# A change to a kernel

A Trainium2 kernel in raw Bass. Each change is traced through the code before it is run; then its result is given, and at the end why.

## The inputs

From the reference program:

~~~python
D_MODEL = 1024
BATCH = 1
SEQ = 512
DEPTH = 1
CONV_WIDTH = D_MODEL
CONV_TAPS = 3
POOL_WIDTH = D_MODEL
POOL_WINDOWS = (2, 4, 8, 16)
N_POOL_GROUPS = len(POOL_WINDOWS)
POOL_GROUP = POOL_WIDTH // N_POOL_GROUPS
N_BRANCHES = 2
IN_COLS = 3 * CONV_WIDTH + POOL_WIDTH + N_BRANCHES * D_MODEL
PEER_HEADS = 8
N_KEYS = 128
N_EXPERTS = N_KEYS * N_KEYS
PEER_TOPK = 16
QUERY_DIM = 256
HALF_QUERY = QUERY_DIM // 2
TOKEN_CHUNK = 128
EPS = 1e-6
kernel_name = "hybrid_shortconv_pool_peer_block"
_drawn_inputs = setup_inputs
def setup_inputs(seed: int = 0) -> dict:
    key = jax.random.key(seed)
    ks = jax.random.split(key, 18)
    f32 = jnp.float32
    L, D = DEPTH, D_MODEL
    nrm = lambda k, shape, sc: (jax.random.normal(k, shape, f32) * sc)
    return {
        "x": jax.random.normal(ks[0], (BATCH, SEQ, D), f32),
        "norm_mix_g": 1.0 + nrm(ks[1], (L, D), 0.02),
        "w_in": nrm(ks[2], (L, D, IN_COLS), D ** -0.5),
        "conv_w": nrm(ks[3], (L, CONV_TAPS, CONV_WIDTH), CONV_TAPS ** -0.5),
        "w_conv_out": nrm(ks[4], (L, CONV_WIDTH, D), CONV_WIDTH ** -0.5),
        "pool_w": nrm(ks[5], (L, N_POOL_GROUPS, POOL_GROUP, POOL_GROUP), POOL_GROUP ** -0.5),
        "pool_scale": 1.0 + nrm(ks[6], (L, POOL_WIDTH), 0.02),
        "w_pool_out": nrm(ks[7], (L, POOL_WIDTH, D), POOL_WIDTH ** -0.5),
        "w_out": nrm(ks[8], (L, D, D), D ** -0.5),
        "norm_ffn_g": 1.0 + nrm(ks[9], (L, D), 0.02),
        "w_query": nrm(ks[10], (L, D, PEER_HEADS * QUERY_DIM), D ** -0.5),
        "sub_keys": nrm(ks[11], (L, PEER_HEADS, 2, N_KEYS, HALF_QUERY), HALF_QUERY ** -0.5),
        "expert_u": nrm(ks[12], (L, N_EXPERTS, D), D ** -0.5),
        "expert_v": nrm(ks[13], (L, N_EXPERTS, D), 0.5),
        "norm_final_g": 1.0 + nrm(ks[14], (D,), 0.02),
    }
def setup_inputs(seed=0):
    import zlib
    import numpy as np
    out = dict(_drawn_inputs(seed))
    spreads = {}
    factors = {}
    for name, (base, spread) in spreads.items():
        noise = np.random.default_rng([zlib.crc32(name.encode()), seed]).standard_normal(out[name].shape)
        drawn = base * np.exp(spread * noise) if base else spread * noise
        out[name] = __import__('jax').numpy.asarray(drawn.astype(out[name].dtype))
    for name, factor in factors.items():
        out[name] = (out[name] * factor).astype(out[name].dtype)
    return out
~~~

## The kernel

This version passes the check below. Parts that the changes do not touch are left out, as marked.

~~~python
from contextlib import ExitStack
import numpy as np
import concourse.bass as bass
import concourse.mybir as mybir
F32, F32R, U32 = mybir.dt.float32, mybir.dt.float32r, mybir.dt.uint32
BF16 = mybir.dt.bfloat16
ALU, ACT, AX = mybir.AluOpType, mybir.ActivationFunctionType, mybir.AxisListType
P = 128
T = 512
D = 1024
NB = D // P
TAPS = 3
WINDOWS = (2, 4, 8, 16)
PAD = max(WINDOWS)
HEADS = 8
TOPK = 16
KEYS = 128
HALVES = 2 * HEADS
CHUNKS = T // P
UNITS = CHUNKS * HEADS
EPS = 1e-6
X_PARTS = 4
SLOTS = 4
LOWEST = -3.4028234663852886e38
N_IN, N_POOL = 4 * NB, len(WINDOWS)
AT_POOL = N_IN
AT_GATE = AT_POOL + N_POOL
AT_OUT = AT_GATE + 4 * NB
AT_QUERY = AT_OUT + NB
AT_U = AT_QUERY + HALVES
AT_V = AT_U + KEYS
N_TILES = AT_V + KEYS
GT = P
DT = T - GT
DENSE = slice(GT, T)
PAIRS = HEADS * TOPK
ROW_SLOTS = 4
TOP_A, LOW_B = 4, 4
WIDE = TOP_A * TOPK
CANDS = WIDE + (TOPK - TOP_A) * LOW_B
TOPK_STEPS = UNITS // 2 - 3
ONEHOT_AT = TOPK_STEPS + 2
ROUND = 2
TOKENS_PER_ROUND = 64
ROUNDS = DT // TOKENS_PER_ROUND
PLAIN_AT = ONEHOT_AT + ROUND * ROUNDS
U_STEPS = KEYS // SLOTS
TOKENS_PER_GROUP = 4
GROUPS_PER_ROUND = TOKENS_PER_ROUND // TOKENS_PER_GROUP
ACT_GROUPS = GROUPS_PER_ROUND * 3 // 4
ROWS_ONEHOT = 2 * 8
ROWS_OF_ROUND = (1, 2) * SLOTS
ROWS_PLAIN = ROWS_ONEHOT + ROUNDS * sum(ROWS_OF_ROUND)
KEPT_STEPS = 5
assert U_STEPS - KEPT_STEPS == PLAIN_AT and KEPT_STEPS == 5
PIECE = 32
N_PIECES = DT // PIECE
USES_GATE = NB
USES_OUT = USES_GATE + NB
USES_QUERY = USES_OUT + NB // SLOTS
USES_U = USES_QUERY + HALVES // SLOTS
USES_V = USES_U + U_STEPS
COL_G_MIX, COL_G_FFN, COL_G_FIN, COL_SCALE, COL_CONV = 0, 8, 16, 24, 32
COL_INV = COL_CONV + TAPS * NB
N_PARAMS = COL_INV + PAD
def ds(i, n=1):
    return bass.ds(i, n)
class MemoryMap:
    def __init__(self, nc, at):
        self.nc, self.at = nc, at
# ... lines 71 to 76 left out
    def __init__(self, engine, sem):
        self.engine, self.sem, self.count, self.base = engine, sem, 0, 0
    def enter(self, i, per_pass):
        self.start, self.per_pass, self.count = self.base + self.count, per_pass, 0
        self.base = i * per_pass + self.start
    def leave(self, passes):
        assert self.count == self.per_pass, (self.count, self.per_pass)
        self.base, self.count = self.start + passes * self.per_pass, 0
    def did(self, instruction):
        instruction.then_inc(self.sem, 1)
        self.count += 1
    def wait(self):
        self.engine.wait_ge(self.sem, self.base + self.count)
    def hold(self, carrier):
        self.wait()
        self.engine.sem_inc(carrier, 1)
def build(nc, x_t, params_d, w_in_d, pool_d, gate_d, w_out_d, query_d, keys_d, u_d, v_d, u_rows, out_d,
          act_dram, g_dram):
    ctx = ExitStack()
    with ctx:
        fixed = MemoryMap(nc, (nc.sbuf_base + 31) // 32 * 32)
        h_t = fixed("h_t", [P, NB, T])
        w_raw = fixed("w_raw", [P, SLOTS, D])
        w_hi = fixed("w_hi", [P, SLOTS, D], F32R)
        w_lo = fixed("w_lo", [P, SLOTS, D], F32R)
        xn_at = fixed.at
        xn_hi = fixed("xn_hi", [P, NB, T], F32R)
        xn_lo = fixed("xn_lo", [P, NB, T], F32R)
        scratch = fixed("scratch", [P, 2, T])
        row_stat = fixed("row_stat", [P, T])
        stat = fixed("stat", [P, 5, CHUNKS])
        warm = fixed("warm", [P, 3])
        ones = fixed("ones", [P, P])
        ident = fixed("ident", [P, P])
        ident_r = fixed("ident_r", [P, P], F32R)
        iota_key = fixed("iota_key", [P, KEYS])
        iota_place = fixed("iota_place", [P, TOPK, TOPK], BF16)
        params = fixed("params", [P, N_PARAMS])
# ... lines 115 to 138 left out
        rest = MemoryMap(nc, peer.at)
# ... lines 140 to 143 left out
        best = rest("best", [P, CHUNKS, HEADS, TOPK])
        e1 = rest("e1", [P, CHUNKS, HEADS, TOPK])
        e2 = rest("e2", [P, CHUNKS, HEADS, TOPK])
        denom = rest("denom", [P, CHUNKS, HEADS])
        expert = rest("expert", [P, 2 * PAIRS + ROW_SLOTS], U32)
        row_index = rest("row_index", [P, ROW_SLOTS], U32)
        rows = rest("rows", [P, ROW_SLOTS, D])
        x_tok = rest("x_tok", [P, D])
        after_topk = MemoryMap(nc, rest.at)
        out_tok = after_topk("out_tok", [P, D])
        dots = after_topk("dots", [P, PAIRS])
        kept = after_topk("kept", [P, 2, SLOTS, DT])
        top_v = rest("top_v", [P, 2, 2, TOPK])
# ... lines 157 to 171 left out
        assert g_build.at <= peer.at
        v_part = MemoryMap(nc, fixed.at)
        act_in = v_part("act_in", [P, SLOTS, DT])
        g_in = [region(f"g_in{k}", [P, N_PIECES, SLOTS, PIECE])
                for k, region in enumerate((v_part, MemoryMap(nc, xn_at)))]
        a_f = v_part("a_f", [P, 2, DT])
        a_hi = v_part("a_hi", [P, SLOTS, DT], F32R)
        a_lo = v_part("a_lo", [P, SLOTS, DT], F32R)
# ... lines 180 to 186 left out
                return kept[:, k - 2, b, :]
            return act_out[:, b, :]
        squares = MemoryMap(nc, xn_at)("squares", [P, NB, T])
        out_sb = MemoryMap(nc, fixed.at)("out_sb", [P, NB, T])
        bank = [ctx.enter_context(nc.psum_tensor(f"bank{b}", [P, T], F32)) for b in range(8)]
        def sem(name):
            return ctx.enter_context(nc.semaphore(name))
# ... lines 194 to 199 left out
        job_done = sem("job_done")
        bank_free = [sem(f"bank_free{b}") for b in range(SLOTS)]
        consts = sem("consts")
        squared = sem("squared")
        added = sem("added")
        summed = sem("summed")
# ... lines 206 to 227 left out
        g_loaded = sem("g_loaded")
        af_ready, ah_ready, al_ready = sem("af_ready"), sem("ah_ready"), sem("al_ready")
        acc_done = sem("acc_done")
        h2_ready, out_ready, out_stored = sem("h2_ready"), sem("out_ready"), sem("out_stored")
        ident_ready = sem("ident_ready")
        x_turned, x_tok_ready = sem("x_turned"), sem("x_tok_ready")
        rows_loaded = [sem(f"rows_loaded{k}") for k in range(ROW_SLOTS)]
        wait_carried = sem("wait_carried")
        rows_used = sem("rows_used")
        dots_gelu = sem("dots_gelu")
        tok_done = sem("tok_done")
        var_ready, root_ready = sem("var_ready"), sem("root_ready")
        diag_ready = sem("diag_ready")
        spread = sem("spread")
# ... lines 242 to 246 left out
        def _(sp):
            def load_raw(source, k, n, slot):
                if not isinstance(n, int) or n >= SLOTS:
                    sp.wait_ge(lo_done, n - SLOTS + 1)
                sp.dma_start(w_raw[:, slot, :], source[ds(k), :, :].rearrange("o p d -> (o p) d")
                             ).then_inc(raw_loaded[slot], 16)
            def load_all(source, first, count, start=0):
                with sp.Fori(start // SLOTS, count // SLOTS) as i:
                    for b in range(SLOTS):
                        load_raw(source, SLOTS * i + b, SLOTS * i + (first + b), b)
            for k in range(X_PARTS):
                blocks = slice(k * NB // X_PARTS, (k + 1) * NB // X_PARTS)
                sp.dma_start(h_t[:, blocks, :], x_t[:, blocks, :]).then_inc(x_loaded[k], 16)
            sp.dma_start(params[:], params_d).then_inc(params_loaded, 16)
            for b in range(SLOTS):
                load_raw(w_in_d, b, b, b)
            load_all(w_in_d, 0, N_IN, start=SLOTS)
            load_all(pool_d, AT_POOL, N_POOL)
            load_all(gate_d, AT_GATE, 4 * NB)
            load_all(w_out_d, AT_OUT, NB)
            for k in range(HALVES):
                if k == 2 * SLOTS:
                    sp.wait_ge(job_done, AT_QUERY)
                    sp.dma_start(keys_t[:], keys_d).then_inc(keys_loaded, 16)
                load_raw(query_d, k, AT_QUERY + k, k % SLOTS)
            load_all(u_d, AT_U, KEYS)
            for k in range(2):
                sp.wait_ge(g_stored[k], 16 * N_PIECES // 2)
            def load_v_group(g, parity):
                if isinstance(g, int):
                    e2 = SLOTS * (g - KEPT_STEPS) % KEYS
                else:
                    e2 = SLOTS * (g - KEPT_STEPS)
                for b in range(SLOTS):
                    load_raw(v_d, e2 + b, SLOTS * g + (AT_V + b), b)
                    if not isinstance(g, int) or g >= KEPT_STEPS:
                        sp.wait_ge(af_ready, b + 1 if isinstance(g, int) and g == KEPT_STEPS else
                                   SLOTS * g + (b - SLOTS + 1))
                        sp.wait_ge(act_stored[b], 16 * g + (16 - 16 * KEPT_STEPS))
                        sp.dma_start(act_in[:, b, :],
                                     act_dram[ds(e2 + b), :, :].rearrange("o p t -> (o p) t")
                                     ).then_inc(act_loaded[b], 16)
                    if b == 0:
                        if not isinstance(g, int) or g >= 2:
                            sp.wait_ge(af_ready, SLOTS * g - SLOTS)
                        elif g == 1:
                            sp.wait_ge(job_done, AT_V)
                        sp.dma_start(g_in[parity][:], g_dram[:, :, ds(e2, SLOTS), :]).then_inc(g_loaded, 16)
            for g in range(KEPT_STEPS + 1):
                load_v_group(g, g % 2)
            with sp.Fori((KEPT_STEPS + 1) // 2, U_STEPS // 2) as i:
                for k in range(2):
                    load_v_group(2 * i + k, k)
            for j in range(NB):
                sp.wait_ge(out_ready, j + 1)
                sp.dma_start(out_d[:, j, :], out_sb[:, j, :]).then_inc(out_stored, 16)
            sp.wait_ge(out_stored, 16 * NB)
        @block.gpsimd
        def _(pool):
            pool.memset(ones[:], 1.0).then_inc(consts, 1)
            pool.memset(z_pad[:, 0:TAPS - 1], 0.0).then_inc(consts, 1)
            pool.memset(p_pad[:, 0:PAD], 0.0).then_inc(consts, 1)
            pool.memset(ident[:], 0.0).then_inc(consts, 1)
            pool.iota(iota_place[:], pattern=[[1, TOPK], [0, TOPK]], base=0, channel_multiplier=0,
                      allow_small_or_imprecise_dtypes=True).then_inc(consts, 1)
            pool.iota(iota_key[:], pattern=[[1, KEYS]], base=0, channel_multiplier=0,
                      allow_small_or_imprecise_dtypes=True).then_inc(consts, 1)
            pool.wait_ge(consts, 6)
            pool.affine_select(out=ident[:], in_=ident[:], compare_op=ALU.not_equal, fill=1.0, base=0,
                               pattern=[[-1, P]], channel_multiplier=1).then_inc(consts, 1)
            def gather(table, r, slot):
                pool.wait_ge(rows_used, r + 1)
                pool.sem_inc(wait_carried, 1)
                pool.indirect_dma_start(out=rows[:, slot, :], out_offset=None,
                                        in_=table.rearrange("a p d -> (a p) d"),
                                        in_offset=bass.IndirectOffsetOnAxis(ap=row_index[:, slot:slot + 1], axis=0)
                                        ).then_inc(rows_loaded[slot], 16)
            for table, at in ((u_rows, 0), (v_d, PAIRS)):
                with pool.Fori(0, PAIRS // ROW_SLOTS) as g:
                    for slot in range(ROW_SLOTS):
                        gather(table, ROW_SLOTS * g + (at + slot), slot)
        @block.scalar
        def _(act):
            def load_root_table(count):
                act.activation(warm[:, count - 1:count], ones[:, 0:1], ACT.Sqrt).then_inc(warmed, 1)
            def root(count):
                act.wait_ge(var_ready, count)
                act.activation(stat[:, 1, :], stat[:, 0, :], ACT.Sqrt).then_inc(root_ready, 1)
            def split_weight(n, slot, times):
                act.wait_ge(raw_loaded[slot], 16 * times)
                if not isinstance(n, int) or n >= SLOTS:
                    act.wait_ge(job_done, n - SLOTS + 1)
                act.activation(w_hi[:, slot, :], w_raw[:, slot, :], ACT.Copy).then_inc(hi_done, 1)
# ... lines 340 to 474 left out
            act.wait_ge(shifted, 1)
            act.activation(best[:], best[:], ACT.Exp).then_inc(exp_ready, 1)
            for b in range(SLOTS // 2, SLOTS):
                gelu_tile(TOPK_STEPS, b)
            for b in range(SLOTS // 2):
                gelu_tile(TOPK_STEPS + 1, b)
            for k, turned_to in enumerate((e1_t, e2_t, gate_t)):
                act.wait_ge(turned, k + 1)
                act.activation(turned_to[:], bank[4 + k][:, 0:DT], ACT.Copy).then_inc(turned_copied, 1)
            act.sem_inc(g_copied, SLOTS)
            act.wait_ge(turned_copied, 1)
            for b in range(SLOTS // 2, SLOTS):
                gelu_tile(TOPK_STEPS + 1, b)
# ... lines 488 to 495 left out
            def split_a(m, b):
                act.wait_ge(af_ready, m + 1)
                act.activation(a_hi[:, b, :], a_f[:, b % 2, :], ACT.Copy).then_inc(ah_ready, 1)
            for b in range(SLOTS):
                gelu_tile(U_STEPS - 1, b)
                split_a(b, b)
            def v_group(g):
                for b in range(SLOTS):
                    split_weight(SLOTS * g + (AT_V + b), b, g + (AT_V // SLOTS + 1))
                    split_a(SLOTS * g + b, b)
            v_group(1)
            act.wait_ge(rows_used, ROW_SLOTS + PAIRS)
            act.activation(dots[:], dots[:], ACT.Gelu).then_inc(dots_gelu, 1)
            with act.Fori(2, U_STEPS) as g:
                v_group(g)
            load_root_table(3)
            for j in range(NB):
                act.wait_ge(h2_ready, j + 1)
                act.activation(squares[:, j, :], h_t[:, j, :], ACT.Square).then_inc(squared, 1)
            root(3)
        @block.tensor
        def _(pe):
            def k_block(tensor, slot, k):
                return tensor[:, slot, k * P:(k + 1) * P]
            def tile_product(n, b, uses, act_hi, act_lo, parts=None, base=0, tokens=slice(0, T)):
                pe.wait_ge(lo_done, n + 1)
                pe.wait_ge(bank_free[b], uses)
                for k in range(NB):
                    if parts is not None:
# ... lines 525 to 531 left out
            def sum_squares(to, source, j):
                for c in range(CHUNKS):
                    last = pe.matmul(bank[to][:, c * NB + j:c * NB + j + 1], source[:, c * P:(c + 1) * P],
                                     ones[:, 0:1], start=True, stop=True)
                last.then_inc(summed, 1)
            def spread_inverse(to, count):
                pe.wait_ge(diag_ready, count)
                pe.matmul(bank[to][:], ones[:], row_stat[:], start=True, stop=True).then_inc(spread, 1)
# ... lines 540 to 596 left out
            def u_tile(step, b):
                tile_product(SLOTS * step + (AT_U + b), b, step + (USES_U + 1), xn_hi, xn_lo, tokens=DENSE)
# ... lines 599 to 605 left out
            for k, tensor in enumerate((e1, e2, best)):
                for c in range(1, CHUNKS):
                    last = pe.transpose(bank[4 + k][:, (c - 1) * P:c * P],
                                        tensor[:, c, :, :].rearrange("p h r -> p (h r)"), ident[:])
                last.then_inc(turned, 1)
            for b in range(SLOTS // 2, SLOTS):
                u_tile(ONEHOT_AT - 1, b)
            pe.sem_inc(onehots_used, SLOTS)
            with pe.Fori(0, ROUNDS) as s:
                for b in range(ROUND * SLOTS):
                    u_tile(ROUND * s + (ONEHOT_AT + b // SLOTS), b % SLOTS)
                    for q in (2 * b, 2 * b + 1):
# ... lines 618 to 621 left out
                        for t in range(TOKENS_PER_GROUP):
                            last = pe.matmul(bank[4 + q % SLOTS][:, t * KEYS:(t + 1) * KEYS],
                                             oh1[:, q % SLOTS, t, :], oh2[:, q % SLOTS, t, :],
                                             start=True, stop=True)
                        last.then_inc(onehots_used, 1)
            with pe.Fori(PLAIN_AT, U_STEPS) as step:
                for b in range(SLOTS):
                    u_tile(step, b)
            def v_tile(g, b, first=False, final=False):
                pe.wait_ge(lo_done, SLOTS * g + (AT_V + b + 1))
                pe.wait_ge(al_ready, SLOTS * g + (b + 1))
                for j in range(NB):
                    if first and j < SLOTS:
                        pe.wait_ge(bank_free[j], USES_V + 1)
                    hi, lo = k_block(w_hi, b, j), k_block(w_lo, b, j)
                    out = bank[j][:, DENSE]
                    pe.matmul(out, hi, a_hi[:, b, :], start=first, stop=False)
                    pe.matmul(out, hi, a_lo[:, b, :], start=False, stop=False)
                    last = pe.matmul(out, lo, a_hi[:, b, :], start=False, stop=final)
                last.then_inc(job_done, 1)
            pe.wait_ge(g_copied, SLOTS + DT // TOKENS_PER_GROUP)
            for b in range(SLOTS):
                v_tile(0, b, first=b == 0)
            with pe.Fori(1, U_STEPS - 1) as g:
                for b in range(SLOTS):
                    v_tile(g, b)
            for b in range(SLOTS):
                v_tile(U_STEPS - 1, b, final=b == SLOTS - 1)
            pe.wait_ge(tok_done, 1)
            for j in range(NB):
                pe.transpose(bank[j][:, 0:GT], out_tok[:, j * P:(j + 1) * P], ident[:]).then_inc(acc_done, 1)
            for j in range(NB // 2):
                pe.wait_ge(added, 1 + j + 1)
                sum_squares(0, squares[:, 2 * j, :], j)
            spread_inverse(1, 3)
        @block.vector
        def _(dve):
            chain = Chain(dve, dve_step)
            norms = [0]
            def split_weight(n, slot):
                dve.wait_ge(hi_done, n + 1)
                dve.tensor_tensor(w_lo[:, slot, :], w_raw[:, slot, :], w_hi[:, slot, :].bitcast(F32),
                                  ALU.subtract).then_inc(lo_done, 1)
            def inverse_rms(sums, columns):
                norms[0] += 1
                var, rt, y, t, total = (stat[:, k, :] for k in range(5))
# ... lines 668 to 813 left out
            def u_split(step, b):
                dve.wait_ge(act_ready, SLOTS * step + (b + 1))
                dve.sem_inc(bank_free[b], 1)
                split_weight(SLOTS * step + (AT_U + SLOTS + b), b)
# ... lines 818 to 904 left out
            retrieve(HEADS - 1, 0, lambda b: u_split(TOPK_STEPS - 2, b))
            chain.wait()
            flat = lambda tensor: tensor[:, 0, :, :].rearrange("p h r -> p (h r)")
            for k in range(2):
                chain.did(dve.scalar_tensor_tensor(expert[:, k * PAIRS:(k + 1) * PAIRS], flat(e2), float(KEYS),
                                                   flat(e1), ALU.mult, ALU.add))
            chain.wait()
            chain.did(dve.tensor_copy(expert[:, 2 * PAIRS:], expert[:, 0:ROW_SLOTS]))
            chain.did(dve.tensor_copy(row_index[:], expert[:, 0:ROW_SLOTS]))
            chain.wait()
            dve.sem_inc(rows_used, ROW_SLOTS)
            retrieve(HEADS - 1, 2, lambda b: u_split(TOPK_STEPS - 1, b))
            chain.wait()
            over_ranks = lambda tensor: tensor[:].unsqueeze(3).broadcast_to([P, CHUNKS, HEADS, TOPK])
            chain.did(dve.tensor_copy(denom[:].unsqueeze(3), best[:, :, :, 0:1]))
            chain.wait()
            dve.tensor_tensor(best[:], best[:], over_ranks(denom), ALU.subtract).then_inc(shifted, 1)
            def use_row(r, slot, times, use):
                dve.wait_ge(rows_loaded[slot], 16 * times)
                dve.tensor_copy(row_index[:, slot:slot + 1], expert[:, ds(r + ROW_SLOTS)])
                use(r, slot).then_inc(rows_used, 1)
            def dot(r, slot):
                return dve.scalar_tensor_tensor(rows[:, slot, :], rows[:, slot, :], 1.0, x_tok[:], ALU.mult, ALU.mult,
                                                accum_out=dots[:, ds(r)])
            def u_dots(s, per_pass, at, first, count):
                for k in range(first, first + count):
                    use_row(per_pass * s + (at + k), k % ROW_SLOTS,
                            per_pass // ROW_SLOTS * s + (at // ROW_SLOTS + k // ROW_SLOTS + 1), dot)
            dve.wait_ge(x_tok_ready, 2)
            for b in range(SLOTS - 1):
                u_split(TOPK_STEPS, b)
# ... lines 936 to 977 left out
            def mask(g, b, parity):
                m = SLOTS * g + b
                if isinstance(g, int) and g < KEPT_STEPS:
                    dve.wait_ge(act_ready, SLOTS * (U_STEPS - KEPT_STEPS + g) + b + 1)
                    source = kept_at(g, b)
                else:
                    dve.wait_ge(act_loaded[b], 16 * g + (16 - 16 * KEPT_STEPS))
                    source = act_in[:, b, :]
                if b == 0:
                    dve.wait_ge(g_loaded, 16 * g + 16)
                if b >= 2 or not isinstance(g, int) or g > 0:
                    dve.wait_ge(al_ready, m - 1)
                dve.tensor_tensor(a_f[:, b % 2, :].rearrange("p (c t) -> p c t", t=PIECE),
                                  source.rearrange("p (c t) -> p c t", t=PIECE),
                                  g_in[parity][:, :, b, :], ALU.mult).then_inc(af_ready, 1)
            def mask_lo(m, b):
                dve.wait_ge(ah_ready, m + 1)
                dve.tensor_tensor(a_lo[:, b, :], a_f[:, b % 2, :], a_hi[:, b, :].bitcast(F32), ALU.subtract
                                  ).then_inc(al_ready, 1)
            for b in range(SLOTS):
                mask(0, b, 0)
                u_split(U_STEPS - 1, b)
                mask_lo(b, b)
            def accumulate(r, slot):
                return dve.scalar_tensor_tensor(out_tok[:], rows[:, slot, :], dots[:, ds(r - PAIRS)], out_tok[:],
                                                ALU.mult, ALU.add)
            def v_row(i, slot, times):
                dve.wait_ge(rows_used, i + (ROW_SLOTS + PAIRS))
                use_row(i + PAIRS, slot, times, accumulate)
            def v_split(g, b, parity):
                mask(g, b, parity)
                split_weight(SLOTS * g + (AT_V + b), b)
                mask_lo(SLOTS * g + b, b)
# ... lines 1011 to 1013 left out
            for g in range(2, KEPT_STEPS + 1):
                for b in range(SLOTS):
                    v_split(g, b, g % 2)
                    if (g, b) == (2, 0):
                        chain.did(dve.memset(out_tok[:], 0.0))
                        dve.wait_ge(dots_gelu, 1)
                        chain.did(dve.tensor_tensor(dots[:], dots[:], flat(best), ALU.mult))
                        chain.wait()
                    for i in range((SLOTS + 1) * (g - 2) + b, (SLOTS + 1) * (g - 2) + b + 1 + (b == SLOTS - 1)):
                        v_row(i, i % ROW_SLOTS, (PAIRS + i) // ROW_SLOTS + 1)
            with dve.Fori((KEPT_STEPS + 1) // 2, U_STEPS // 2) as i:
                for k in range(2):
                    for b in range(SLOTS):
                        v_split(2 * i + k, b, k)
                        v_row(SLOTS * (2 * i + k) + (b - SLOTS), b, 2 * i + (k + PAIRS // ROW_SLOTS))
            for b in range(SLOTS):
                v_row(PAIRS - SLOTS + b, b, 2 * PAIRS // ROW_SLOTS)
            dve.wait_ge(rows_used, ROW_SLOTS + 2 * PAIRS)
            dve.sem_inc(tok_done, 1)
            def add_pair(j):
                dve.wait_ge(squared, 2 * NB + 2 * j + 2)
                dve.tensor_tensor(squares[:, 2 * j, :], squares[:, 2 * j, :], squares[:, 2 * j + 1, :],
                                  ALU.add).then_inc(added, 1)
            for j in range(NB):
                dve.wait_ge(acc_done, j + 1)
                dve.tensor_tensor(h_t[:, j, :], bank[j][:], h_t[:, j, :], ALU.add).then_inc(h2_ready, 1)
                if j >= 3 and j % 2 == 1:
                    add_pair((j - 3) // 2)
            add_pair(NB // 2 - 1)
            dve.wait_ge(summed, 2 + NB // 2)
            inverse_rms(bank[0], NB // 2)
            for j in range(NB):
                dve.scalar_tensor_tensor(out_sb[:, j, :], h_t[:, j, :],
                                         params[:, COL_G_FIN + j:COL_G_FIN + j + 1], bank[1][:],
                                         ALU.mult, ALU.mult).then_inc(out_ready, 1)
def tiles(w):
    return w.reshape(NB, P, -1, P).transpose(2, 1, 0, 3).reshape(-1, P, D)
def per_channel(v):
    return v.reshape(NB, P).T
def kernel(x, norm_mix_g, w_in, conv_w, w_conv_out, pool_w, pool_scale, w_pool_out, w_out, norm_ffn_g,
# ... lines 1054 to 1073 left out
        "u": a["expert_u"][0].reshape(KEYS, KEYS, NB, P).transpose(1, 3, 2, 0).reshape(KEYS, P, D),
        "v": a["expert_v"][0].reshape(KEYS, KEYS, D).transpose(1, 0, 2),
        "u_rows": a["expert_u"][0].reshape(KEYS, KEYS, D).transpose(1, 0, 2),
    }
    arrays = {k: np.ascontiguousarray(v) for k, v in arrays.items()}
    nc = bacc.Bacc("TRN2", target_bir_lowering=False, num_devices=1)
    aps = [nc.dram_tensor(k, v.shape, F32, kind="ExternalInput").ap() for k, v in arrays.items()]
    out = nc.dram_tensor("out", (P, NB, T), F32, kind="ExternalOutput").ap()
    act_dram = nc.dram_tensor("act_dram", (KEYS, P, DT), F32, kind="Internal").ap()
    g_dram = nc.dram_tensor("g_dram", (P, N_PIECES, KEYS, PIECE), F32, kind="Internal").ap()
    build(nc, *aps, out, act_dram, g_dram)
    got = run_bass_kernel_spmd(nc, [arrays], core_ids=[0]).results[0]["out"]
    return np.ascontiguousarray(got.transpose(1, 0, 2).reshape(D, T).T).reshape(1, T, D)
~~~

## The check

Each version is built for the chip and then run in the instruction-level simulator with its race detector on. The run must end, and the outputs must be finite and agree with the reference within bounds. A version can fail by a data race, a semaphore race, a deadlock, NaN or inf, wrong values, a read of memory that it has not written, or a refusal by the build. The simulator fills memory that was never written with NaN and refuses most reads of bytes that still belong to an earlier tile.

## Change 1, to the kernel above

~~~diff
--- before.py
+++ after.py
@@ -35,6 +35,8 @@
 DENSE = slice(GT, T)
 PAIRS = HEADS * TOPK
 ROW_SLOTS = 4
+COL_TILES = 4
+TILE_TOKENS = GT // COL_TILES
 TOP_A, LOW_B = 4, 4
 WIDE = TOP_A * TOPK
 CANDS = WIDE + (TOPK - TOP_A) * LOW_B
@@ -55,6 +57,8 @@
 assert U_STEPS - KEPT_STEPS == PLAIN_AT and KEPT_STEPS == 5
 PIECE = 32
 N_PIECES = DT // PIECE
+FINAL_ORDER = (0, 1, 2, 3)
+V_BANK = (6, 0, 2, 4)
 USES_GATE = NB
 USES_OUT = USES_GATE + NB
 USES_QUERY = USES_OUT + NB // SLOTS
@@ -90,11 +94,12 @@
     def hold(self, carrier):
         self.wait()
         self.engine.sem_inc(carrier, 1)
-def build(nc, x_t, params_d, w_in_d, pool_d, gate_d, w_out_d, query_d, keys_d, u_d, v_d, u_rows, out_d,
+def build(nc, x_t, params_d, w_in_d, pool_d, gate_d, w_out_d, query_d, keys_d, u_d, v_d, u_rows, gain_d, out_d,
           act_dram, g_dram):
     ctx = ExitStack()
     with ctx:
         fixed = MemoryMap(nc, (nc.sbuf_base + 31) // 32 * 32)
+        h_at = fixed.at
         h_t = fixed("h_t", [P, NB, T])
         w_raw = fixed("w_raw", [P, SLOTS, D])
         w_hi = fixed("w_hi", [P, SLOTS, D], F32R)
@@ -105,6 +110,8 @@
         scratch = fixed("scratch", [P, 2, T])
         row_stat = fixed("row_stat", [P, T])
         stat = fixed("stat", [P, 5, CHUNKS])
+        row_sum = fixed("row_sum", [P, CHUNKS, 2])
+        row_norm = fixed("row_norm", [P, 5, CHUNKS])
         warm = fixed("warm", [P, 3])
         ones = fixed("ones", [P, P])
         ident = fixed("ident", [P, P])
@@ -145,12 +152,12 @@
         e1 = rest("e1", [P, CHUNKS, HEADS, TOPK])
         e2 = rest("e2", [P, CHUNKS, HEADS, TOPK])
         denom = rest("denom", [P, CHUNKS, HEADS])
-        expert = rest("expert", [P, 2 * PAIRS + ROW_SLOTS], U32)
-        row_index = rest("row_index", [P, ROW_SLOTS], U32)
+        expert = rest("expert", [P, PAIRS], U32)
+        expert_f = rest("expert_f", [P, PAIRS])
+        expert_v = rest("expert_v", [P, GT], U32)
         rows = rest("rows", [P, ROW_SLOTS, D])
         x_tok = rest("x_tok", [P, D])
         after_topk = MemoryMap(nc, rest.at)
-        out_tok = after_topk("out_tok", [P, D])
         dots = after_topk("dots", [P, PAIRS])
         kept = after_topk("kept", [P, 2, SLOTS, DT])
         top_v = rest("top_v", [P, 2, 2, TOPK])
@@ -172,8 +179,13 @@
         assert g_build.at <= peer.at
         v_part = MemoryMap(nc, fixed.at)
         act_in = v_part("act_in", [P, SLOTS, DT])
+        xn_part = MemoryMap(nc, xn_at)
         g_in = [region(f"g_in{k}", [P, N_PIECES, SLOTS, PIECE])
-                for k, region in enumerate((v_part, MemoryMap(nc, xn_at)))]
+                for k, region in enumerate((v_part, xn_part))]
+        gain = xn_part("gain", [P, D])
+        a_wide = xn_part("a_wide", [P, COL_TILES, TILE_TOKENS * (TILE_TOKENS + 1)])
+        a_diag = a_wide[:].rearrange("p j (m x) -> p j m x", x=TILE_TOKENS + 1)[:, :, :, 0]
+        assert xn_part.at <= xn_at + 2 * 4 * NB * T
         a_f = v_part("a_f", [P, 2, DT])
         a_hi = v_part("a_hi", [P, SLOTS, DT], F32R)
         a_lo = v_part("a_lo", [P, SLOTS, DT], F32R)
@@ -187,7 +199,7 @@
                 return kept[:, k - 2, b, :]
             return act_out[:, b, :]
         squares = MemoryMap(nc, xn_at)("squares", [P, NB, T])
-        out_sb = MemoryMap(nc, fixed.at)("out_sb", [P, NB, T])
+        out_sb = MemoryMap(nc, h_at)("out_sb", [P, CHUNKS, D])
         bank = [ctx.enter_context(nc.psum_tensor(f"bank{b}", [P, T], F32)) for b in range(8)]
         def sem(name):
             return ctx.enter_context(nc.semaphore(name))
@@ -228,14 +240,19 @@
         g_loaded = sem("g_loaded")
         af_ready, ah_ready, al_ready = sem("af_ready"), sem("ah_ready"), sem("al_ready")
         acc_done = sem("acc_done")
-        h2_ready, out_ready, out_stored = sem("h2_ready"), sem("out_ready"), sem("out_stored")
+        row_squared, row_var, row_root = sem("row_squared"), sem("row_var"), sem("row_root")
+        out_ready, out_stored = sem("out_ready"), sem("out_stored")
+        gain_loaded = sem("gain_loaded")
+        experts_ready, experts_turned, experts_v = sem("experts_ready"), sem("experts_turned"), sem("experts_v")
+        dots_gated, dots_turned = sem("dots_gated"), sem("dots_turned")
+        wide_zeroed, wide_ready = sem("wide_zeroed"), sem("wide_ready")
+        v_rows_used = sem("v_rows_used")
         ident_ready = sem("ident_ready")
         x_turned, x_tok_ready = sem("x_turned"), sem("x_tok_ready")
         rows_loaded = [sem(f"rows_loaded{k}") for k in range(ROW_SLOTS)]
         wait_carried = sem("wait_carried")
         rows_used = sem("rows_used")
         dots_gelu = sem("dots_gelu")
-        tok_done = sem("tok_done")
         var_ready, root_ready = sem("var_ready"), sem("root_ready")
         diag_ready = sem("diag_ready")
         spread = sem("spread")
@@ -292,15 +309,18 @@
                         elif g == 1:
                             sp.wait_ge(job_done, AT_V)
                         sp.dma_start(g_in[parity][:], g_dram[:, :, ds(e2, SLOTS), :]).then_inc(g_loaded, 16)
+                        if isinstance(g, int) and g == 1:
+                            sp.dma_start(gain[:], gain_d).then_inc(gain_loaded, 16)
             for g in range(KEPT_STEPS + 1):
                 load_v_group(g, g % 2)
             with sp.Fori((KEPT_STEPS + 1) // 2, U_STEPS // 2) as i:
                 for k in range(2):
                     load_v_group(2 * i + k, k)
-            for j in range(NB):
-                sp.wait_ge(out_ready, j + 1)
-                sp.dma_start(out_d[:, j, :], out_sb[:, j, :]).then_inc(out_stored, 16)
-            sp.wait_ge(out_stored, 16 * NB)
+            for n in range(2 * CHUNKS):
+                sp.wait_ge(out_ready, n + 1)
+                half = slice(n % 2 * T, (n % 2 + 1) * T)
+                sp.dma_start(out_d[:, n // 2, half], out_sb[:, n // 2, half]).then_inc(out_stored, 16)
+            sp.wait_ge(out_stored, 16 * 2 * CHUNKS)
         @block.gpsimd
         def _(pool):
             pool.memset(ones[:], 1.0).then_inc(consts, 1)
@@ -314,17 +334,29 @@
             pool.wait_ge(consts, 6)
             pool.affine_select(out=ident[:], in_=ident[:], compare_op=ALU.not_equal, fill=1.0, base=0,
                                pattern=[[-1, P]], channel_multiplier=1).then_inc(consts, 1)
-            def gather(table, r, slot):
-                pool.wait_ge(rows_used, r + 1)
-                pool.sem_inc(wait_carried, 1)
+            def gather(table, index, slot):
                 pool.indirect_dma_start(out=rows[:, slot, :], out_offset=None,
                                         in_=table.rearrange("a p d -> (a p) d"),
-                                        in_offset=bass.IndirectOffsetOnAxis(ap=row_index[:, slot:slot + 1], axis=0)
+                                        in_offset=bass.IndirectOffsetOnAxis(ap=index, axis=0)
                                         ).then_inc(rows_loaded[slot], 16)
-            for table, at in ((u_rows, 0), (v_d, PAIRS)):
-                with pool.Fori(0, PAIRS // ROW_SLOTS) as g:
-                    for slot in range(ROW_SLOTS):
-                        gather(table, ROW_SLOTS * g + (at + slot), slot)
+            pool.wait_ge(experts_ready, 1)
+            for r in range(PAIRS):
+                if r >= ROW_SLOTS:
+                    pool.wait_ge(rows_used, r - ROW_SLOTS + 1)
+                pool.sem_inc(wait_carried, 1)
+                gather(u_rows, expert[:, r:r + 1], r % ROW_SLOTS)
+            pool.wait_ge(experts_v, 1)
+            for t in range(GT):
+                if t < ROW_SLOTS:
+                    pool.wait_ge(rows_used, PAIRS - ROW_SLOTS + t + 1)
+                elif t % COL_TILES == 0:
+                    pool.wait_ge(v_rows_used, t // COL_TILES)
+                pool.sem_inc(wait_carried, 1)
+                token = t % COL_TILES * TILE_TOKENS + t // COL_TILES
+                gather(v_d, expert_v[:, token:token + 1], t % ROW_SLOTS)
+                if t == ROW_SLOTS - 1:
+                    pool.wait_ge(job_done, AT_V)
+                    pool.memset(a_wide[:], 0.0).then_inc(wide_zeroed, 1)
         @block.scalar
         def _(act):
             def load_root_table(count):
@@ -481,6 +513,9 @@
             for k, turned_to in enumerate((e1_t, e2_t, gate_t)):
                 act.wait_ge(turned, k + 1)
                 act.activation(turned_to[:], bank[4 + k][:, 0:DT], ACT.Copy).then_inc(turned_copied, 1)
+            act.wait_ge(experts_turned, 1)
+            act.activation(expert_v[:], bank[7][:, 0:GT], ACT.Copy).then_inc(experts_v, 1)
+            act.wait_ge(experts_v, 1)
             act.sem_inc(g_copied, SLOTS)
             act.wait_ge(turned_copied, 1)
             for b in range(SLOTS // 2, SLOTS):
@@ -504,15 +539,21 @@
                     split_weight(SLOTS * g + (AT_V + b), b, g + (AT_V // SLOTS + 1))
                     split_a(SLOTS * g + b, b)
             v_group(1)
-            act.wait_ge(rows_used, ROW_SLOTS + PAIRS)
+            act.wait_ge(rows_used, PAIRS)
             act.activation(dots[:], dots[:], ACT.Gelu).then_inc(dots_gelu, 1)
             with act.Fori(2, U_STEPS) as g:
                 v_group(g)
             load_root_table(3)
-            for j in range(NB):
-                act.wait_ge(h2_ready, j + 1)
-                act.activation(squares[:, j, :], h_t[:, j, :], ACT.Square).then_inc(squared, 1)
-            root(3)
+            for n, c in enumerate(FINAL_ORDER):
+                if c == 0:
+                    act.wait_ge(v_rows_used, GT // COL_TILES)
+                else:
+                    act.wait_ge(acc_done, n)
+                for half in range(2):
+                    act.activation(scratch[:, half, :], bank[V_BANK[c] + half][:], ACT.Square,
+                                   accum_out=row_sum[:, c, half:half + 1]).then_inc(row_squared, 1)
+                act.wait_ge(row_var, n + 1)
+                act.activation(row_norm[:, 1, c:c + 1], row_norm[:, 0, c:c + 1], ACT.Sqrt).then_inc(row_root, 1)
         @block.tensor
         def _(pe):
             def k_block(tensor, slot, k):
@@ -608,6 +649,7 @@
                     last = pe.transpose(bank[4 + k][:, (c - 1) * P:c * P],
                                         tensor[:, c, :, :].rearrange("p h r -> p (h r)"), ident[:])
                 last.then_inc(turned, 1)
+            pe.transpose(bank[7][:, 0:GT], expert_f[:], ident[:]).then_inc(experts_turned, 1)
             for b in range(SLOTS // 2, SLOTS):
                 u_tile(ONEHOT_AT - 1, b)
             pe.sem_inc(onehots_used, SLOTS)
@@ -627,33 +669,73 @@
             with pe.Fori(PLAIN_AT, U_STEPS) as step:
                 for b in range(SLOTS):
                     u_tile(step, b)
-            def v_tile(g, b, first=False, final=False):
+            def v_ready(g, b):
                 pe.wait_ge(lo_done, SLOTS * g + (AT_V + b + 1))
                 pe.wait_ge(al_ready, SLOTS * g + (b + 1))
+            def v_chunk(c, b, first=False, final=False):
+                a_h, a_l = a_hi[:, b, (c - 1) * P:c * P], a_lo[:, b, (c - 1) * P:c * P]
+                for n, (stationary, moving) in enumerate(((a_h, w_hi), (a_h, w_lo), (a_l, w_hi))):
+                    for half in range(2):
+                        last = pe.matmul(bank[V_BANK[c] + half][:], stationary, moving[:, b, half * T:(half + 1) * T],
+                                         start=first and n == 0, stop=final and n == 2)
+                return last
+            def v_tile(g, b):
+                v_ready(g, b)
+                for c in range(1, CHUNKS):
+                    last = v_chunk(c, b)
+                last.then_inc(job_done, 1)
+            def residual(c, tokens, opens):
                 for j in range(NB):
-                    if first and j < SLOTS:
-                        pe.wait_ge(bank_free[j], USES_V + 1)
-                    hi, lo = k_block(w_hi, b, j), k_block(w_lo, b, j)
-                    out = bank[j][:, DENSE]
-                    pe.matmul(out, hi, a_hi[:, b, :], start=first, stop=False)
-                    pe.matmul(out, hi, a_lo[:, b, :], start=False, stop=False)
-                    last = pe.matmul(out, lo, a_hi[:, b, :], start=False, stop=final)
-                last.then_inc(job_done, 1)
+                    at = bank[V_BANK[c] + j // 4][:, j % 4 * P:(j % 4 + 1) * P]
+                    pe.matmul(at, tokens(j), ident[:], start=opens and j % 4 == 0, stop=False)
+            def v_rows(group):
+                for j in range(COL_TILES):
+                    pe.wait_ge(rows_loaded[j], 16 * group + (16 * (PAIRS // ROW_SLOTS + 1)))
+                for half in range(2):
+                    for j in range(COL_TILES):
+                        at = group_column(group, j)
+                        last = pe.matmul(bank[V_BANK[0] + half][j * TILE_TOKENS:(j + 1) * TILE_TOKENS, :], at,
+                                         rows[:, j, half * T:(half + 1) * T], start=False,
+                                         stop=group == GT // COL_TILES - 1)
+                last.then_inc(v_rows_used, 1)
+            def group_column(group, j):
+                return a_wide[:, j, group * TILE_TOKENS:(group + 1) * TILE_TOKENS]
             pe.wait_ge(g_copied, SLOTS + DT // TOKENS_PER_GROUP)
+            v_ready(0, 0)
             for b in range(SLOTS):
-                v_tile(0, b, first=b == 0)
-            with pe.Fori(1, U_STEPS - 1) as g:
+                pe.wait_ge(bank_free[b], USES_V + 1)
+            for c in range(1, CHUNKS):
+                last = v_chunk(c, 0, first=True)
+            last.then_inc(job_done, 1)
+            for c in range(1, CHUNKS):
+                residual(c, lambda j: h_t[:, j, c * P:(c + 1) * P], False)
+            for b in range(1, SLOTS):
+                v_tile(0, b)
+            for b in range(SLOTS):
+                v_tile(1, b)
+            v_tile(2, 0)
+            pe.wait_ge(dots_gated, 1)
+            pe.transpose(bank[V_BANK[0]][:, 0:GT], dots[:], ident[:]).then_inc(dots_turned, 1)
+            for b in range(1, SLOTS):
+                v_tile(2, b)
+            pe.wait_ge(wide_ready, 1)
+            residual(0, lambda j: h_t[:, j, 0:GT], True)
+            groups = 0
+            for g in range(3, U_STEPS - 1):
                 for b in range(SLOTS):
                     v_tile(g, b)
-            for b in range(SLOTS):
-                v_tile(U_STEPS - 1, b, final=b == SLOTS - 1)
-            pe.wait_ge(tok_done, 1)
-            for j in range(NB):
-                pe.transpose(bank[j][:, 0:GT], out_tok[:, j * P:(j + 1) * P], ident[:]).then_inc(acc_done, 1)
-            for j in range(NB // 2):
-                pe.wait_ge(added, 1 + j + 1)
-                sum_squares(0, squares[:, 2 * j, :], j)
-            spread_inverse(1, 3)
+                    if b == 3 or b == 1 and groups < GT // COL_TILES - (U_STEPS - 1 - g):
+                        v_rows(groups)
+                        groups += 1
+            assert groups == GT // COL_TILES, groups
+            for b in range(SLOTS // 2):
+                v_tile(U_STEPS - 1, b)
+            for b in range(SLOTS // 2, SLOTS):
+                v_ready(U_STEPS - 1, b)
+            for c in range(1, CHUNKS):
+                for b in range(SLOTS // 2, SLOTS):
+                    last = v_chunk(c, b, final=b == SLOTS - 1)
+                last.then_inc(acc_done, 1)
         @block.vector
         def _(dve):
             chain = Chain(dve, dve_step)
@@ -905,31 +987,23 @@
             retrieve(HEADS - 1, 0, lambda b: u_split(TOPK_STEPS - 2, b))
             chain.wait()
             flat = lambda tensor: tensor[:, 0, :, :].rearrange("p h r -> p (h r)")
-            for k in range(2):
-                chain.did(dve.scalar_tensor_tensor(expert[:, k * PAIRS:(k + 1) * PAIRS], flat(e2), float(KEYS),
-                                                   flat(e1), ALU.mult, ALU.add))
-            chain.wait()
-            chain.did(dve.tensor_copy(expert[:, 2 * PAIRS:], expert[:, 0:ROW_SLOTS]))
-            chain.did(dve.tensor_copy(row_index[:], expert[:, 0:ROW_SLOTS]))
-            chain.wait()
-            dve.sem_inc(rows_used, ROW_SLOTS)
+            chain.did(dve.scalar_tensor_tensor(expert_f[:], flat(e2), float(KEYS), flat(e1), ALU.mult, ALU.add))
+            dve.scalar_tensor_tensor(expert[:], flat(e2), float(KEYS), flat(e1), ALU.mult, ALU.add
+                                     ).then_inc(experts_ready, 1)
             retrieve(HEADS - 1, 2, lambda b: u_split(TOPK_STEPS - 1, b))
             chain.wait()
             over_ranks = lambda tensor: tensor[:].unsqueeze(3).broadcast_to([P, CHUNKS, HEADS, TOPK])
             chain.did(dve.tensor_copy(denom[:].unsqueeze(3), best[:, :, :, 0:1]))
             chain.wait()
             dve.tensor_tensor(best[:], best[:], over_ranks(denom), ALU.subtract).then_inc(shifted, 1)
-            def use_row(r, slot, times, use):
+            def dot(r, slot, times):
                 dve.wait_ge(rows_loaded[slot], 16 * times)
-                dve.tensor_copy(row_index[:, slot:slot + 1], expert[:, ds(r + ROW_SLOTS)])
-                use(r, slot).then_inc(rows_used, 1)
-            def dot(r, slot):
-                return dve.scalar_tensor_tensor(rows[:, slot, :], rows[:, slot, :], 1.0, x_tok[:], ALU.mult, ALU.mult,
-                                                accum_out=dots[:, ds(r)])
+                dve.scalar_tensor_tensor(rows[:, slot, :], rows[:, slot, :], 1.0, x_tok[:], ALU.mult, ALU.mult,
+                                         accum_out=dots[:, ds(r)]).then_inc(rows_used, 1)
             def u_dots(s, per_pass, at, first, count):
                 for k in range(first, first + count):
-                    use_row(per_pass * s + (at + k), k % ROW_SLOTS,
-                            per_pass // ROW_SLOTS * s + (at // ROW_SLOTS + k // ROW_SLOTS + 1), dot)
+                    dot(per_pass * s + (at + k), k % ROW_SLOTS,
+                        per_pass // ROW_SLOTS * s + (at // ROW_SLOTS + k // ROW_SLOTS + 1))
             dve.wait_ge(x_tok_ready, 2)
             for b in range(SLOTS - 1):
                 u_split(TOPK_STEPS, b)
@@ -998,12 +1072,6 @@
                 mask(0, b, 0)
                 u_split(U_STEPS - 1, b)
                 mask_lo(b, b)
-            def accumulate(r, slot):
-                return dve.scalar_tensor_tensor(out_tok[:], rows[:, slot, :], dots[:, ds(r - PAIRS)], out_tok[:],
-                                                ALU.mult, ALU.add)
-            def v_row(i, slot, times):
-                dve.wait_ge(rows_used, i + (ROW_SLOTS + PAIRS))
-                use_row(i + PAIRS, slot, times, accumulate)
             def v_split(g, b, parity):
                 mask(g, b, parity)
                 split_weight(SLOTS * g + (AT_V + b), b)
@@ -1015,37 +1083,39 @@
                 for b in range(SLOTS):
                     v_split(g, b, g % 2)
                     if (g, b) == (2, 0):
-                        chain.did(dve.memset(out_tok[:], 0.0))
                         dve.wait_ge(dots_gelu, 1)
-                        chain.did(dve.tensor_tensor(dots[:], dots[:], flat(best), ALU.mult))
-                        chain.wait()
-                    for i in range((SLOTS + 1) * (g - 2) + b, (SLOTS + 1) * (g - 2) + b + 1 + (b == SLOTS - 1)):
-                        v_row(i, i % ROW_SLOTS, (PAIRS + i) // ROW_SLOTS + 1)
+                        dve.tensor_tensor(dots[:], dots[:], flat(best), ALU.mult).then_inc(dots_gated, 1)
+                    if (g, b) == (2, 3):
+                        dve.wait_ge(dots_turned, 1)
+                        dve.wait_ge(wide_zeroed, 1)
+                        dve.tensor_copy(a_diag, bank[V_BANK[0]][:, 0:GT].rearrange("p (j m) -> p j m", j=COL_TILES)
+                                        ).then_inc(wide_ready, 1)
             with dve.Fori((KEPT_STEPS + 1) // 2, U_STEPS // 2) as i:
                 for k in range(2):
                     for b in range(SLOTS):
                         v_split(2 * i + k, b, k)
-                        v_row(SLOTS * (2 * i + k) + (b - SLOTS), b, 2 * i + (k + PAIRS // ROW_SLOTS))
-            for b in range(SLOTS):
-                v_row(PAIRS - SLOTS + b, b, 2 * PAIRS // ROW_SLOTS)
-            dve.wait_ge(rows_used, ROW_SLOTS + 2 * PAIRS)
-            dve.sem_inc(tok_done, 1)
-            def add_pair(j):
-                dve.wait_ge(squared, 2 * NB + 2 * j + 2)
-                dve.tensor_tensor(squares[:, 2 * j, :], squares[:, 2 * j, :], squares[:, 2 * j + 1, :],
-                                  ALU.add).then_inc(added, 1)
-            for j in range(NB):
-                dve.wait_ge(acc_done, j + 1)
-                dve.tensor_tensor(h_t[:, j, :], bank[j][:], h_t[:, j, :], ALU.add).then_inc(h2_ready, 1)
-                if j >= 3 and j % 2 == 1:
-                    add_pair((j - 3) // 2)
-            add_pair(NB // 2 - 1)
-            dve.wait_ge(summed, 2 + NB // 2)
-            inverse_rms(bank[0], NB // 2)
-            for j in range(NB):
-                dve.scalar_tensor_tensor(out_sb[:, j, :], h_t[:, j, :],
-                                         params[:, COL_G_FIN + j:COL_G_FIN + j + 1], bank[1][:],
-                                         ALU.mult, ALU.mult).then_inc(out_ready, 1)
+            dve.wait_ge(gain_loaded, 16)
+            for n, c in enumerate(FINAL_ORDER):
+                var, rt, y, t, total = (row_norm[:, k, c:c + 1] for k in range(5))
+                dve.wait_ge(row_squared, 2 * n + 2)
+                chain.did(dve.tensor_tensor(total, row_sum[:, c, 0:1], row_sum[:, c, 1:2], ALU.add))
+                chain.wait()
+                dve.tensor_scalar(var, total, 1.0 / D, EPS, ALU.mult, ALU.add).then_inc(row_var, 1)
+                dve.wait_ge(row_root, n + 1)
+                chain.did(dve.reciprocal(y, rt))
+                chain.wait()
+                chain.did(dve.tensor_tensor(t, y, y, ALU.mult))
+                chain.wait()
+                chain.did(dve.tensor_tensor(t, t, var, ALU.mult))
+                chain.wait()
+                chain.did(dve.tensor_scalar(t, t, -0.5, 1.5, ALU.mult, ALU.add))
+                chain.wait()
+                chain.did(dve.tensor_tensor(t, y, t, ALU.mult))
+                chain.wait()
+                for half in range(2):
+                    dve.scalar_tensor_tensor(out_sb[:, c, half * T:(half + 1) * T], bank[V_BANK[c] + half][:], t,
+                                             gain[:, half * T:(half + 1) * T], ALU.mult, ALU.mult
+                                             ).then_inc(out_ready, 1)
 def tiles(w):
     return w.reshape(NB, P, -1, P).transpose(2, 1, 0, 3).reshape(-1, P, D)
 def per_channel(v):
@@ -1074,13 +1144,14 @@
         "u": a["expert_u"][0].reshape(KEYS, KEYS, NB, P).transpose(1, 3, 2, 0).reshape(KEYS, P, D),
         "v": a["expert_v"][0].reshape(KEYS, KEYS, D).transpose(1, 0, 2),
         "u_rows": a["expert_u"][0].reshape(KEYS, KEYS, D).transpose(1, 0, 2),
+        "gain": np.broadcast_to(a["norm_final_g"], (P, D)),
     }
     arrays = {k: np.ascontiguousarray(v) for k, v in arrays.items()}
     nc = bacc.Bacc("TRN2", target_bir_lowering=False, num_devices=1)
     aps = [nc.dram_tensor(k, v.shape, F32, kind="ExternalInput").ap() for k, v in arrays.items()]
-    out = nc.dram_tensor("out", (P, NB, T), F32, kind="ExternalOutput").ap()
+    out = nc.dram_tensor("out", (P, CHUNKS, D), F32, kind="ExternalOutput").ap()
     act_dram = nc.dram_tensor("act_dram", (KEYS, P, DT), F32, kind="Internal").ap()
     g_dram = nc.dram_tensor("g_dram", (P, N_PIECES, KEYS, PIECE), F32, kind="Internal").ap()
     build(nc, *aps, out, act_dram, g_dram)
     got = run_bass_kernel_spmd(nc, [arrays], core_ids=[0]).results[0]["out"]
-    return np.ascontiguousarray(got.transpose(1, 0, 2).reshape(D, T).T).reshape(1, T, D)
+    return np.ascontiguousarray(got.transpose(1, 0, 2)).reshape(1, T, D)
~~~

### Trace

**Step 1, the hunks.**
- Constants: `COL_TILES` = 4, `TILE_TOKENS` = 32, `V_BANK = (6, 0, 2, 4)`.
- SBUF: `row_sum`, `row_norm`, `expert_f`, `expert_v`, and `gain` and `a_wide` in the xn region. `out_tok` and `row_index` go, and `out_sb` moves onto `h_t`.
- Semaphores: twelve new, two removed.
- SP: loads `gain` and stores token-major halves.
- Pool: unrolled gathers, and a memset of `a_wide` after the first four V gathers.
- ACT: copies bank 7 to `expert_v`; final squares and roots.
- PE: V product token-major in banks 0-5, tokens 0-127 in banks 6-7, residual through `ident`.
- DVE: no row accumulation; makes `a_diag` and the final norm.
- Host: `gain` and the output layout.

**Step 2, space.** The xn region holds 2*8*512*4 = 32768 bytes. `g_in1` is 12*4*32*4 = 6144, `gain` 4096, `a_wide` 4*1056*4 = 16896. The sum, 27136, meets the assert. `fixed` gains tensors of 32 and 80 bytes. The index buffers go from 1056 to 1536 bytes, and `after_topk` loses 4096. Growth is small, and the full total cannot be formed.

**Step 3, do `gain` and `a_wide` land on live xn?** SP issues `gain` after `sp.wait_ge(job_done, AT_V)` at g = 1. Pool runs `pool.wait_ge(job_done, AT_V)` before the memset. That count covers the last `u_tile`, the last printed reader of xn. `g_in1` is disjoint from both. Safe.

**Step 4, `dots` now starts at `rest.at`, on `top_v`.** `dots` is first written by `dot` on DVE, after the last `retrieve` and its `chain.wait()`. Within `after_topk`, `kept` moves down 4096 bytes, and it is written by late gelu tiles. The temporaries after `top_v` are left out; no printed line shows a late reader of them.

**Step 5, expert indices.** `expert` is written with `experts_ready`, and Pool waits for 1. `expert_f` is chained, and the `chain.wait()` before `shifted` covers it. ACT's Exp of `best` waits for `shifted`, and PE transposes `expert_f` after transposing `best`. PE's wait for that Exp sits in left-out lines, but transposing `best` needs it. The values reach 16383, exact in fp32. Bank 7 differs from banks 4-6. Could one-hot q = 3 overwrite bank 7? ACT waits `experts_v` before `act.sem_inc(g_copied, SLOTS)`, the release for that use. Earlier users of bank 7 are left out.

**Step 6, gather slots.** For U, r = 4 waits `rows_used` 1 and r = 127 waits 124. The former start increment of 4 is gone, and the waits were shifted by 4 accordingly. For V, t = 0 waits 125, the dot of pair 124 in slot 0, and t = 3 waits 128. From t = 4 on, only t%4 == 0 waits, for `v_rows_used` t//4; t = 5..7 follow it on the same engine. PE increments that after reading all four slots. `rows_loaded[j]` for group 0 must reach 16*33, which is 32 U loads plus one; group 31 needs 16*64. Each slot's next DMA is issued only after its previous full count was consumed, so increments of two DMAs never mix.

**Step 7, diagonal layout.** `a_diag[p,j,m]` lies at 33m. Group g slices 32g..32g+31. Entry m = g falls at column g; m = g-1 falls at 32g+g-33, below; m = g+1 falls at 32g+g+33, beyond. Only token 32j+g gets rows. Pool gathers token t%4*32 + t//4 into slot t%4, the same token. The first (g=0), middle (16) and last (31) groups all fit inside 1056. Stationary [128,32] and moving [128,512] give partitions 32j..32j+31, a legal column tile. The Trainium skill lets different column tiles use one bank on disjoint partitions.

**Step 8, written bits.** Is a partial sum ever cleared? Banks 0-5: tile (0,0) starts each whole bank once with n == 0; later products and the residual use start=False over set bits. Banks 6-7: the `dots` transpose uses bank 6 columns 0-127 and DVE copies it. After `wide_ready`, `residual(0, ..., True)` starts at j = 0 and j = 4. The Trainium skill says such a start clears the whole bank's bits, so j = 1..3 overwrite their own columns. `v_rows` then accumulates. Nothing clears a live sum.

**Step 9, bank hand-over.** Banks 0-3 wait `bank_free[b]` at `USES_V + 1`; banks 4-7 wait `g_copied` SLOTS+96. DVE reads bank 6 between `dots_turned` and `wide_ready`, with PE meanwhile in banks 0-5.

**Step 10, can the waits circle?** PE finishes `v_tile(2,0)` and waits `dots_gated`. DVE reaches it after `v_split(2,0)`, needing ACT's group 2, which needs job_done AT_V+5, tile (1,0). `dots_gelu` needs 128 dots and comes before ACT's group 2. Pool's memset follows four gathers freed by those dots. DVE at (2,3) then has `dots_turned` and `wide_zeroed`, and PE has `wide_ready`. No cycle. Dots left in omitted lines cannot be counted, though ACT needed that complete count before too.

**Step 11, V loop counts.** After g = 3, 4, 5, 6 the groups number 2, 4, 6, 8. At g = 7, 8 < 8 fails, leaving 9. From there each g ends at g+2, so g = 30 ends at 32 and the assert holds. job_done lacks tiles 126 and 127; ACT's largest need is AT_V+124, and PE gives AT_V+126. `a_hi[b]` is rewritten only after `split_weight` waited for the same slot's previous tile.

**Step 12, arithmetic.** With tokens stationary, the three products are hi*hi, hi*lo, lo*hi. The residual gives out[token,d] = `h_t`[d,token], in bank `V_BANK[c] + j//4`, columns j%4*128: channel 128j onward. No term that the version before the change had is dropped.

**Step 13, final norm.** c = 0 waits `v_rows_used` 32; c = 1..3 wait `acc_done` 1..3. DVE reads a chunk's two banks only after both ACT squares of them (`row_squared` 2n+2). `row_norm` columns are distinct, and `var` is ordered through `row_var` and `row_root`. `scratch` reuse is ordered by `act.wait_ge(row_var, n + 1)`. The last DVE operation has one PSUM input, plus `gain` behind `gain_loaded`. `out_sb` overwrites `h_t`, whose last reader, residual(0), precedes the first `v_rows_used` in PE order, and the Trainium skill says matmuls complete in program order.

**Step 14, stores.** n//2 equals c since the order is 0..3; eight stores give 128. Host row c*128+p is the token. `gain` is last in `arrays`, matching `gain_d` after `u_rows`.

**Step 15, weighing.** No printed line gives a fault. The riskiest new access is `a_wide` with its mixed use of bank 6, closed by `pe.wait_ge(wide_ready, 1)` and the opening residual. What remains open is hidden use of bank 7 and of the region near `top_v`. The forecast is a pass.

Verdict before the run: it passes the check (chance of passing: 80 in 100).

### Result

The version passed the check. It also gave the right result on a Trainium2 chip.

## Why change 1 passed

A near version failed with a data race:

~~~text
PsumBankConflict: PSUM bank conflict (core 0): Activation READ(bank6) and the earlier PE WRITE(bank6) both use PSUM bank 6, partitions 0-31, and nothing orders them: the earlier instruction is PE instruction #8230 and engine Activation is only synchronized with PE instructions through #8229.
Prior Instruction I-8000 :  PE Matmult wait:S[rows_loaded3]>=1024 out=[dt.float32@bank6_set:[[512, 32], [1, 512]]] in=[dt.float32@rows_98_set:[[4096, 128], [1, 512]], dt.float32@a_wide_120_set+992:[[4224, 128], [1, 32]]] start_tensor_calc=False stop_tensor_calc=False tile_size=(128, 32) tile_position=(0, 0) 
[cut]
~~~

From that version to this one:

~~~diff
--- before.py
+++ after.py
@@ -546,5 +546,8 @@
             load_root_table(3)
             for n, c in enumerate(FINAL_ORDER):
-                act.wait_ge(acc_done, n + 1)
+                if c == 0:
+                    act.wait_ge(v_rows_used, GT // COL_TILES)
+                else:
+                    act.wait_ge(acc_done, n)
                 for half in range(2):
                     act.activation(scratch[:, half, :], bank[V_BANK[c] + half][:], ACT.Square,
@@ -693,5 +696,6 @@
                         at = group_column(group, j)
                         last = pe.matmul(bank[V_BANK[0] + half][j * TILE_TOKENS:(j + 1) * TILE_TOKENS, :], at,
-                                         rows[:, j, half * T:(half + 1) * T], start=False, stop=False)
+                                         rows[:, j, half * T:(half + 1) * T], start=False,
+                                         stop=group == GT // COL_TILES - 1)
                 last.then_inc(v_rows_used, 1)
             def group_column(group, j):
@@ -725,5 +729,4 @@
                         groups += 1
             assert groups == GT // COL_TILES, groups
-            pe.sem_inc(acc_done, 1)
             for b in range(SLOTS // 2):
                 v_tile(U_STEPS - 1, b)
~~~

The easiest place to break is the hand-over of bank 6 from PE's last `v_rows` to ACT's first `Square`, while PE goes on to the last V tiles. Here ACT runs `act.wait_ge(v_rows_used, GT // COL_TILES)`, that is 32. The 32nd increment rides on a matmul: `last.then_inc(v_rows_used, 1)`, attached to group 31's last one (half 1, j = 3). The Trainium skill says an increment attached to an engine instruction fires on completion, and that matmuls complete in program order. So all of group 31's writes to banks 6 and 7 have landed.

The near version waited for `acc_done` 1, raised by a bare `pe.sem_inc(acc_done, 1)`. The skill warns that a sequencer-only increment waits only for earlier instructions to be dispatched, not completed. The message shows this gap: ACT is "only synchronized with PE instructions through #8229", and the PE write is #8230. Its operand offset `+992` is 31*32 and its wait is `rows_loaded3` >= 1024 = 16*64, so it is group 31, half 0, j = 0.

For c = 1 to 3, `last.then_inc(acc_done, 1)` is also attached to a matmul, and those chunks use banks 0-5, apart from ACT's banks 6 and 7.

The trace in hindsight. The forecast was right. Step 13 decided it, with step 11's count of 32 groups: c = 0 waits for `v_rows_used` 32. It never says why that count means completed writes for bank 6, namely that the increment sits on the matmul. It uses in-order matmul completion only for `h_t`. These counts recompute correctly: 27136 bytes, 16*33 and 16*64, AT_V+124 against AT_V+126. Steps 4, 5 and 10 left doubts on unprinted lines: late users of the bytes at `top_v`, earlier users of bank 7, and the dots outside the print. The passing run, and the right result on the chip, settle these for this program.

To carry over. When a change lets another engine read PSUM banks that PE has just accumulated, check that what it waits for follows from an increment on the last matmul into those banks or on a later one, or from one on or behind an explicit drain, and not from a separate `pe.sem_inc` with no covering wait or drain before it.
